# A change to a kernel

A Trainium2 kernel in raw Bass. Each change is traced through the code before it is run; then its result is given, and at the end why.

## The inputs

From the reference program:

~~~python
D_MODEL = 2048
BATCH = 1
SEQ = 256
DEPTH = 1
DEC_BATCH = 8
DEC_SEQ = 1
PAST_LEN = 2048
PAGE_SIZE = 128
HEAD_DIM = 128
HEADS_PER_GROUP = 4
ATT_GROUPS = ((128, 1), (512, 4), (2048, 16))
N_ATT_GROUPS = len(ATT_GROUPS)
N_ATT_HEADS = N_ATT_GROUPS * HEADS_PER_GROUP
ATT_WIDTH = N_ATT_HEADS * HEAD_DIM
ATT_OUT_WIDTH = HEADS_PER_GROUP * HEAD_DIM
ATT_SCALE = HEAD_DIM ** -0.5
ROPE_THETA = 10000.0
QBLOCK = 128
SSM_WIDTH = D_MODEL // 2
SSM_GROUP = 16
SSM_GROUPS = SSM_WIDTH // SSM_GROUP
SSM_STATE = 64
D_FF = ((8 * D_MODEL // 3 + 127) // 128) * 128
IN_WIDTH = 3 * ATT_WIDTH + SSM_WIDTH + 2 * D_MODEL
RMS_EPS = 1e-6
kernel_name = "dilated_attn_s5_gated_macaron_step"
~~~

The reference program's inputs, by name, type and shape:

~~~text
x_prompt: float32 [1, 256, 2048]
x_sample: float32 [8, 1, 2048]
cache_kv_w128: float32 [1, 8, 2, 128, 4, 128]
cache_kv_w512: float32 [1, 8, 2, 512, 4, 128]
cache_kv_w2048: float32 [1, 8, 2, 2048, 4, 128]
state_ssm_re: float32 [1, 8, 64, 64]
state_ssm_im: float32 [1, 8, 64, 64]
ffn1_norm: float32 [1, 2048]
ffn1_w_gate: float32 [1, 2048, 5504]
ffn1_w_up: float32 [1, 2048, 5504]
ffn1_w_down: float32 [1, 5504, 2048]
mix_norm: float32 [1, 2048]
w_in: float32 [1, 2048, 9728]
q_norm: float32 [1, 12, 128]
k_norm: float32 [1, 12, 128]
ssm_lambda_re: float32 [1, 64, 64]
ssm_lambda_im: float32 [1, 64, 64]
ssm_log_dt: float32 [1, 64]
ssm_b_re: float32 [1, 64, 64, 16]
ssm_b_im: float32 [1, 64, 64, 16]
ssm_c_re: float32 [1, 64, 16, 64]
ssm_c_im: float32 [1, 64, 16, 64]
ssm_d: float32 [1, 1024]
glu_w: float32 [1, 1024, 1024]
glu_b: float32 [1, 1024]
w_attn_branch: float32 [1, 512, 2048]
w_ssm_branch: float32 [1, 1024, 2048]
w_out: float32 [1, 2048, 2048]
ffn2_norm: float32 [1, 2048]
ffn2_w_gate: float32 [1, 2048, 5504]
ffn2_w_up: float32 [1, 2048, 5504]
ffn2_w_down: float32 [1, 5504, 2048]
~~~

## The kernel

This version passes the check below. Parts that the changes do not touch are left out, as marked.

~~~python
import numpy as np
import concourse.bass as bass
from concourse import mybir
D = 2048
P = 128
KD = D // P
NT = 256
NS = 8
T = NT + NS
FF = 5504
HD = 128
NSLOT = 4
# ... lines 13 to 19 left out
STEP = 4
NB = NT // STEP
# ... lines 22 to 27 left out
RING = 4
LEAD = 3
KS = 4
# ... lines 31 to 45 left out
V_NORM, V_HEAD, V_GLU, NV = (0, 16, 32), 48, 72, 80
# ... lines 47 to 60 left out
    for first, width, base in ((0, P, C_MASK0), (P, NT, C_MASK1)):
# ... lines 62 to 86 left out
def below(n, limit):
    return isinstance(n, int) and n < limit
def loop(eng, ph, body, peel=0, tail=0):
# ... lines 90 to 105 left out
def build_layer(nc, A, O):
    f32, f32r = mybir.dt.float32, mybir.dt.float32r
    ALU, ACT, AX = mybir.AluOpType, mybir.ActivationFunctionType, mybir.AxisListType
    PH, TOTAL = plan()
# ... lines 110 to 116 left out
    def tile(name, shape, dt=f32, at=None):
        if at is None:
            at = region(4 * int(np.prod(shape[1:])))
        return nc.alloc_sbuf_tensor_at(name, shape, dt, offset=at)
# ... lines 121 to 127 left out
    CH = 4 * KD * T
    raw = tile("raw", [P, RING, KS, 256])
    w_hi = tile("w_hi", [P, RING, KS, 256], f32r)
    w_lo = tile("w_lo", [P, RING, KS, 256], f32r)
    rstd = tile("rstd", [P, T])
    sd = tile("sd", [P, T])
    ident, mean_w, head_w, ones = (tile(n, [P, P]) for n in ("ident", "mean_w", "head_w", "ones"))
    vec = tile("vec", [P, NV])
    small = tile("small", [P, 4])
    eps_t, halfpi_t = small[:, 0:1], small[:, 1:2]
    RX = region(CH)
    x_t = tile("x_t", [P, KD, T], f32, RX)
# ... lines 140 to 142 left out
    RG = region(2 * CH)
    xg_hi, xg_lo = tiles(RG, 2 * CH, ("xg_hi", [P, KD, T], f32r), ("xg_lo", [P, KD, T], f32r))
    s_hi, s_lo, zs_v = tiles(RG, 2 * CH, ("s_hi", [P, SC, T], f32r), ("s_lo", [P, SC, T], f32r), ("zs_v", [P, SC, T]))
    y_rows = tile("y_rows", [P, 3, D], f32, RG)
    RA = region(2 * CH)
    act_hi, act_lo = tiles(RA, 2 * CH, ("act_hi", [P, KD, T], f32r), ("act_lo", [P, KD, T], f32r))
    x_rows = tile("x_rows", [P, 3, D], f32, RA)
    gates = tile("gates", [P, 2 * KD, T], f32, RA)
    masks, probs, probs_t, dec_p, dec_diag = tiles(
        RA + CH, CH, ("masks", [P, NG * (P + NT)]), ("probs", [P, NG * (P + NT)]),
# ... lines 153 to 158 stand in the diff
    RQ = region(8 * T)
    ssq = tile("ssq", [P, 2, T], f32, RQ)
    qb0 = tile("qb0", [P, NSLOT * HD], f32, RT + 32 * T)
    qb = [qb0, qb1]
    head_sd = tile("head_sd", [P, 2, T], f32, RQ)
    QKV = 4 * (2 * NH * T + 2 * NH * HD)
# ... lines 165 to 204 left out
    pa = nc.alloc_psum_tensor("pa", [P, 4, 512], f32)
    pb = nc.alloc_psum_tensor("pb", [P, 4, 512], f32)
    ssm_tab = nc.dram_tensor("ssm_tab", [SC, P, TB], f32).ap()
    q_dram = nc.dram_tensor("q_dram", [NG * NS, NSLOT * HD], f32).ap()
    kv_dram = nc.dram_tensor("kv_dram", [2, NG, NS, NSLOT * HD], f32).ap()
    x_dram = nc.dram_tensor("x_dram", [P, KD * T], f32).ap()
    y_dram = nc.dram_tensor("y_dram", [2, SC, P // 2, 4 * (NS + NB)], f32).ap()
    def sems(names):
# ... lines 213 to 220 stand in the diff
    gate_ready, silu_ready, hid_ready, acthi_ready, actlo_ready = sems("gate_ready silu_ready hid_ready acthi_ready actlo_ready")
    par_loaded, dt_loaded, dt_rows, prm_t, prm_ready, dt_ready = sems("par_loaded dt_loaded dt_rows prm_t prm_ready dt_ready")
    angles_ready, trig_ready, den_ready, inv_ready, step_done = sems("angles_ready trig_ready den_ready inv_ready step_done")
    tab_stored, e_stored, b_loaded, pre_ready, bb_done, bbt_ready, ca_ready, ca_im_ready, k_done, kbig_ready = sems(
        "tab_stored e_stored b_loaded pre_ready bb_done bbt_ready ca_ready ca_im_ready k_done kbig_ready")
    ca_step, k_step = sems("ca_step k_step")
    d_zero, lags_open = sems("d_zero lags_open")
    u_ready, u4_zero, u4_loaded, spilled, const_loaded = sems("u_ready u4_zero u4_loaded spilled const_loaded")
    head_sq, stat_done, head_sd_ready, head_inv, t1_ready, rot_ready, cos_ready, qk_ready = sems(
        "head_sq stat_done head_sd_ready head_inv t1_ready rot_ready cos_ready qk_ready")
    heads_t, rows_ready, rows_stored, v_new_ready, samples_t, samples_ready, qk_new_ready = sems(
# ... lines 232 to 235 left out
    prod_ready, sc_ready, kq_ready, ds_done, dmax_ready, dexp_ready, dec_step, diag_ready, dt_done, dec_ready = sems(
        "prod_ready sc_ready kq_ready ds_done dmax_ready dexp_ready dec_step diag_ready dt_done dec_ready")
    vs_ready, v_step, v_sum_ready, pv_done, pv_read = sems("vs_ready v_step v_sum_ready pv_done pv_read")
    s_done, sm_ready, sm_step, nmax_ready, exp_ready, inv_sum, pn_ready, p_t, pt_ready, att_done, att_read = sems(
        "s_done sm_ready sm_step nmax_ready exp_ready inv_sum pn_ready p_t pt_ready att_done att_read")
    tab_loaded = [nc.alloc_semaphore(f"tab_loaded{k}") for k in range(2)]
    xs_zero, su_done, sv_ready, zr_ready, zi_step, zr_step, scan_ready, xi_ready, xr_ready, y_done, y_read = sems(
        "xs_zero su_done sv_ready zr_ready zi_step zr_step scan_ready xi_ready xr_ready y_done y_read")
    y_stored, yt_loaded, yl_loaded, gelu_ready, zhi_ready, zlo_ready, sgl_ready, shi_ready, slo_ready = sems(
        "y_stored yt_loaded yl_loaded gelu_ready zhi_ready zlo_ready sgl_ready shi_ready slo_ready")
    xnew_step, st_t, st_rows_ready = sems("xnew_step st_t st_rows_ready")
    att_hi_ready, att_lo_ready, sig_ready, prod_s, m_ready, x_back = sems("att_hi_ready att_lo_ready sig_ready prod_s m_ready x_back")
    yt_ready, yrow_ready, stored = sems("yt_ready yrow_ready stored")
# ... lines 249 to 265 left out
    with block:
        @block.sync
        def _(sync):
            n_stored = [0]
            def put(ph, i, j, src, kt=KS, mt=256):
                slot, turn, n = ph.slab(i, j)
                if not below(n, RING):
                    sync.wait_ge(lo_ready, n - (RING - 1))
# ... lines 274 to 276 left out
                sync.dma_start(dst, src.rearrange("(k p) m -> p k m", p=P)).then_inc(slab_loaded[slot], 16)
# ... lines 278 to 284 left out
            def x_columns(k):
                part = slice(k * D // 4, (k + 1) * D // 4)
                sync.dma_start(x_rows[:, 0:2, part], A["x_prompt"][0].rearrange("(b p) d -> p b d", p=P)[:, :, part]).then_inc(rows_loaded[k], 16)
# ... lines 288 to 297 left out
            def ffn(f):
                wg, wu, wd = (A[f"ffn{f + 1}_w_{x}"][0] for x in ("gate", "up", "down"))
                for b in range(3):
                    up0 = 48 * (8 * b + 21 * f)
                    down0 = 32 * (4 * b + 8 * f)
                    def up(i, ph=PH[f"up{f}{b}"], b=b, up0=up0):
                        first = (f, b) == (0, 0) and below(i, 1)
# ... lines 305 to 328 left out
            for name, col0 in (("u", UOFF), ("q", 0), ("k", NH * HD), ("v", 2 * NH * HD), ("gates_a", GOFF)):
                ph = PH[name]
                for i in range(ph.iters):
                    for j in range(4):
# ... lines 333 to 341 left out
                        if q_slab == 0:
                            sync.wait_ge(slab_used, q_end("down02"))
                            sync.dma_start(masks[:], A["consts"][:, C_MASK0:NC]).then_inc(const_loaded, 16)
                            sync.wait_ge(tab_stored, 16 * 3 * SC)
                            sync.wait_ge(e_stored, 16 * SC)
                            sync.dma_start(cs[:].rearrange("p a t -> p (a t)"), A["consts"][:, 0:2 * T]).then_inc(const_loaded, 16)
                        if 8 <= q_slab < 32:
# ... lines 349 to 353 left out
                            s, col, part = (n // 4, NS, n // 4) if n < 16 else (0, 0, STEP) if n < 20 else (STEP - 1, NS + NB, STEP)
                            width = NB if n < 16 else NS
                            for g in range(2):
                                row, at = 32 * jj + 16 * g, 64 * (jj % 2) + 16 * s
                                sync.dma_start(u4[at:at + 16, 2 * (jj // 2) + g::4, col:col + width],
                                               u_t[row:row + 16, :, part * NB:part * NB + width]).then_inc(u4_loaded, 16)
                        if 0 <= v_slab - UNIT_LOAD < len(UNITS):
# ... lines 361 to 375 left out
                            sync.dma_start(qb[n % 2][:], q_dram[g * NS + b:g * NS + b + 1, :].to_broadcast([P, 512])).then_inc(qb_loaded[n % 2], 16)
# ... lines 377 to 383 left out
            def load_y(half, m):
                jj, g = m // 2, m % 2
                if m == 0:
                    sync.wait_ge(y_stored, 128 * half + 128)
                row, t = 32 * jj + 16 * g, 2 * (jj // 2) + g
                src = y_dram[jj % 2, 4 * half:4 * half + 4].rearrange("k (s c) (a n) -> c (k s) a n", s=STEP, a=4)[:, :, t, NS:NS + NB]
                sync.dma_start(yt_v[row:row + 16, 4 * half:4 * half + 4, :].rearrange("c k (s n) -> c (k s) n", s=STEP), src).then_inc(yt_loaded, 16)
# ... lines 391 to 455 left out
        def _(act):
            def split_hi(ph, i, j):
                slot, turn, n = ph.slab(i, j)
                if isinstance(n, int) and n >= TOTAL:
                    return
                act.wait_ge(slab_loaded[slot], 16 * turn + 16)
                if not below(n, RING):
                    act.wait_ge(slab_used, n - (RING - 1))
                act.activation(w_hi[:, slot], raw[:, slot], ACT.Copy).then_inc(hi_ready, 1)
            def split_x(c, odd, cnt, gain0, ready, count):
                act.wait_ge(ready, count)
                if not below(cnt, 2):
                    act.wait_ge(ssq_ready, cnt - 1)
                for u in range(2):
                    ins = act.activation(xg_hi[:, bass.ds(2 * c + u, 1), :], x_t[:, bass.ds(2 * c + u, 1), :],
                                         ACT.Copy, scale=vec[:, bass.ds(gain0 + 2 * c + u, 1)])
                ins.then_inc(xhi_ready, 1)
# ... lines 473 to 487 stand in the diff
            def ssm_params(i, j):
                if i == 2 and j == 2:
                    act.wait_ge(prm_t, 1)
                    act.activation(vec[:, KD:NV], pb[:, 1, P + KD:P + NV], ACT.Copy).then_inc(prm_ready, 1)
                    act.activation(prm[:], pb[:, 1, 0:P], ACT.Copy).then_inc(prm_ready, 1)
                    act.activation(x0_t[:].rearrange("p a b t -> p (a b t)"), pb[:, 2, :], ACT.Copy).then_inc(prm_ready, 1)
# ... lines 494 to 513 left out
            def ffn(f):
                names = [f"up{f}0", f"down{f}0", f"up{f}1", f"down{f}1", f"up{f}2", f"single{f}", f"down{f}2"]
                for nm in names:
                    ph = PH[nm]
                    if nm.startswith("down"):
                        kts = pair_slabs(nm)
                        def down(i):
                            for j in range(ph.slabs):
                                split_hi(ph, i, j + LEAD)
                                if nm in NORM_AFTER and j % len(kts) == len(kts) - 1:
                                    r, g = NORM_AFTER[nm], j // len(kts)
                                    c = i * ph.groups + g
                                    split_x(c, g % 2, 8 * r + c, V_NORM[r], evacuated, ph.group(i, g) + 1)
                        loop(act, ph, down, ph.iters if nm == LAST else 0)
                        continue
                    w = 1 if nm.startswith("single") else 2
                    half = ph.slabs // 2
                    def up(i):
                        h, tile0 = HID0[nm] + i, 10 if w == 1 else 2 * i
# ... lines 533 to 544 stand in the diff
                            if j == (6 if first else half - 1):
                                act.wait_ge(gate_ready, h + 1)
                                act.activation(silu_v[:, 0:w], gate_v[:, 0:w], ACT.Silu).then_inc(silu_ready, 1)
                            if nm == "up01":
                                store_table(i, j)
                            if nm == "up01" and j == 4:
# ... lines 551 to 554 left out
                                act.activation(bb_t[:], pb[:, 0, :], ACT.Copy)
                                for g in range(2):
                                    at = slice(64 * g, 64 * g + 64)
                                    ins = act.activation(c_t[at], pb[at, 1, 0:256].rearrange("p (a t g c) -> p a t g c", a=2, t=4, g=2)[:, :, :, g],
                                                         ACT.Copy)
                                ins.then_inc(bbt_ready, 1)
                            if j == ph.slabs - 1:
                                act.wait_ge(hid_ready, h + 1)
                                act.activation(act_hi[:, bass.ds(tile0, w), :], hid_v[:, 0:w], ACT.Copy).then_inc(acthi_ready, 1)
# ... lines 564 to 566 left out
            def head_sq_root(x, j):
# ... lines 568 to 572 left out
                if j == 3 and x < NH:
# ... lines 574 to 576 left out
                    act.activation(sq_v[:], gate_v[:], ACT.Square).then_inc(head_sq, 1)
            def head_rows(x, j):
                if j == 3:
                    for e in turned_pairs(x):
# ... lines 581 to 583 left out
                        if e >= 12:
                            act.activation(v_tok[:, :, 256 * (e - 12):256 * (e - 11)], rows, ACT.Copy).then_inc(rows_ready, 1)
# ... lines 586 to 589 left out
                        act.activation(k_rows[:, t0:2, c0:c0 + 256], rows[:, t0:2], ACT.Copy).then_inc(rows_ready, 1)
# ... lines 591 to 597 left out
                if (x, j) == (14, 1):
                    act.wait_ge(samples_t, 1)
                    act.activation(s_rows[0:SAMPLES, 0:2 * HD], pb[0:SAMPLES, 3, 0:2 * HD], ACT.Copy).then_inc(samples_ready, 1)
                if (x, j) == (18, 2):
                    act.wait_ge(samples_t, 2)
                    act.activation(s_rows[0:SAMPLES, 2 * HD:3 * HD], pb[0:SAMPLES, 3, 0:HD], ACT.Copy).then_inc(samples_ready, 1)
            def attention(i, j):
# ... lines 605 to 609 left out
                if i % 2 == 0 and j == 3:
                    act.wait_ge(inv_sum, h + 1)
                    act.activation(probs[:, 0:NG * P], probs[:, 0:NG * P], ACT.Copy, scale=stat[:, 6:7])
                    act.activation(probs[:, NG * P:], probs[:, NG * P:], ACT.Copy, scale=stat[:, 7:8]).then_inc(pn_ready, 1)
                if i % 2 == 1 and j == 1:
                    act.wait_ge(p_t, h + 1)
                    act.activation(probs_t[:, 0:8], pb[:, 0:2, :].rearrange("p a (b c) -> p (a b) c", b=4), ACT.Copy)
                    act.activation(probs_t[:, 8], pb[:, 2, 0:P], ACT.Copy).then_inc(pt_ready, 1)
                if i % 2 == 1 and j == 3:
                    act.wait_ge(att_done, h + 1)
                    act.activation(att_v[:, h, 0:NT], pb[:, 3, 0:NT], ACT.Copy).then_inc(att_read, 1)
                if i == 7 and j == 0:
# ... lines 622 to 624 left out
                    act.activation(att_hi[:, 0:3, 0:NT], att_v[:, 0:3, 0:NT], ACT.Copy).then_inc(att_hi_ready, 1)
# ... lines 626 to 629 left out
            def read_y(k):
# ... lines 631 to 633 left out
                act.activation(x_fin[:, :, bass.ds(4 * k, 4)], xs[:, :, :, NS + NB], ACT.Copy).then_inc(y_read, 1)
            def gates_b(i, ph=PH["gates_b"]):
                for j in range(8):
# ... lines 637 to 667 left out
                    if below(i, 1) and j == 0:
                        act.wait_ge(att_read, NSLOT)
                        act.activation(att_hi[:, 3, 0:NT], att_v[:, 3, 0:NT], ACT.Copy).then_inc(att_hi_ready, 1)
                    if isinstance(i, int) and i == ph.iters - 1 and j == 6:
                        act.wait_ge(pv_read, NS)
                        act.activation(att_hi[:, :, NT:T], att_v[:, :, NT:T], ACT.Copy).then_inc(att_hi_ready, 1)
            def sigmoid(c):
                act.activation(gates[:, bass.ds(c, 2), :], gates[:, bass.ds(c, 2), :], ACT.Sigmoid).then_inc(sig_ready, 1)
            def vec_load(k, sem):
                name, row, rows = VEC_LOADS[k]
                src = A[name][0]
# ... lines 679 to 681 left out
            def more_loads(c):
                if c == 2:
                    act.dma_start(log_dt[64:96, :], A["ssm_log_dt"][0].rearrange("(t g) -> t g", g=2)).then_inc(dt_loaded, 16)
                    for row, name in ((0, "ssm_lambda_re"), (32, "ssm_lambda_im")):
                        act.dma_start(prm_rows[row:row + 32, :], A[name][0].rearrange("(t g) s -> t (g s)", g=2)).then_inc(par_loaded, 16)
                if c in (3, 4):
                    for t in (2 * c - 6, 2 * c - 5):
                        for g in range(2):
                            src = A["ssm_d"][0].rearrange("(k t g c) -> t g k c", k=SC, t=4, g=2)[t, g]
                            act.dma_start(prm_rows[96 + SC * g:96 + SC * g + SC, 32 * t:32 * t + 32].rearrange("k (a c) -> k a c", a=2),
                                          src[:, None, :].to_broadcast([SC, 2, 16])).then_inc(par_loaded, 16)
                if c in (5, 6):
                    ri, name = c - 5, ("state_ssm_re", "state_ssm_im")[c - 5]
                    act.dma_start(x0_rows[:, ri], A[name][0].rearrange("(k b) (t g) s -> (b t) k (g s)", k=2, g=2)).then_inc(par_loaded, 16)
# ... lines 696 to 716 stand in the diff
                for i in range(ph.iters):
                    x = XQ.get(name, -99) + i
                    for j in range(4):
                        split_hi(ph, i, j + LEAD)
                        if name == "u" and i == 0 and j == 1:
                            root(1)
# ... lines 723 to 729 left out
            for i in range(2):
                for g in range(4):
# ... lines 732 to 734 left out
                    split_hi(PH["attn_branch"], i, g + LEAD)
# ... lines 736 to 740 left out
                    elif g in (1, 3):
# ... lines 742 to 747 left out
                        half = slice(4 * n, 4 * n + 4)
                        act.activation(zs_v[:, half, NT:T], ys_v[:, half], ACT.Gelu_apprx_tanh).then_inc(gelu_ready, 1)
                        act.activation(zs_v[:, half, 0:NT], yt_v[:, half], ACT.Gelu_apprx_tanh).then_inc(gelu_ready, 1)
                        act.wait_ge(gelu_ready, 2 * n + 2)
                        act.activation(zs_hi[:, half], zs_v[:, half], ACT.Copy).then_inc(zhi_ready, 1)
            def glu(i, ph=PH["glu"]):
                for j in range(4):
                    split_hi(ph, i, j + LEAD)
                    if j % 2 == 1:
# ... lines 757 to 765 left out
                        act.activation(s_hi[:, 2 * c:2 * c + 2], up_v[:], ACT.Copy).then_inc(shi_ready, 1)
                    if i == 1 and j == 0:
                        act.wait_ge(st_t, 1)
                        act.activation(st_rows[:, 0:4, :], pb[:, 0, :].rearrange("p (a b) -> p a b", a=4), ACT.Copy)
                        act.activation(st_rows[0:32, 4:6, :], pb[0:32, 1, 0:256].rearrange("p (a b) -> p a b", a=2),
                                       ACT.Copy).then_inc(st_rows_ready, 1)
            loop(act, PH["glu"], glu, 2)
            def merged_hi(c):
                act.wait_ge(m_ready, c + 1)
                act.activation(act_hi[:, bass.ds(2 * c, 2), :], hid_v[:], ACT.Copy).then_inc(acthi_ready, 1)
# ... lines 776 to 784 left out
            def w_out(i, ph=PH["w_out"]):
                for j in range(8):
                    split_hi(ph, i, j + LEAD)
                    if j % 4 == 3:
                        c = 2 * i + j // 4
                        split_x(c, j // 4, 16 + c, V_NORM[2], evacuated, ph.group(i, j // 4) + 1)
# ... lines 791 to 793 left out
        def _(dve):
            def split_lo(ph, i, j):
                slot, turn, n = ph.slab(i, j)
                if isinstance(n, int) and n >= TOTAL:
                    return
                dve.wait_ge(hi_ready, n + 1)
                dve.tensor_tensor(w_lo[:, slot], raw[:, slot], w_hi[:, slot].bitcast(f32), ALU.subtract).then_inc(lo_ready, 1)
            def split_x(c, cnt, gain0):
                dve.wait_ge(xhi_ready, cnt + 1)
                for u in range(2):
                    k = 2 * c + u
                    ins = dve.scalar_tensor_tensor(xg_lo[:, bass.ds(k, 1), :], x_t[:, bass.ds(k, 1), :],
                                                   vec[:, bass.ds(gain0 + k, 1)], xg_hi[:, bass.ds(k, 1), :].bitcast(f32),
                                                   ALU.mult, ALU.subtract)
# ... lines 808 to 821 stand in the diff
                return dve.tensor_tensor(out, pa[:, b:b + w, 0:T], rstd[:, None, :].to_broadcast([P, w, T]), ALU.mult)
            def root(r):
                dve.wait_ge(sd_ready, r + 1)
                dve.reciprocal(rstd[:], sd[:]).then_inc(rstd_ready, 1)
                dve.wait_ge(rstd_ready, r + 1)
            def residual(ph, i, g, j, scale):
# ... lines 828 to 830 left out
                dve.scalar_tensor_tensor(x_t[:, bass.ds(2 * c, 2), :], pa[:, b:b + 2, 0:T], scale,
                                         x_t[:, bass.ds(2 * c, 2), :], ALU.mult, ALU.add).then_inc(evacuated, 1)
                return c
            def ssm_table(i, j):
                if j == 5:
# ... lines 836 to 850 left out
                    dve.tensor_tensor(ca5[:, :, 0, 16:], ca_tmp[:, 0], ca_tmp[:, 1], ALU.subtract).then_inc(ca_ready, 1)
# ... lines 852 to 867 left out
            def ffn(f):
                for nm in [f"up{f}0", f"down{f}0", f"up{f}1", f"down{f}1", f"up{f}2", f"single{f}", f"down{f}2"]:
                    ph = PH[nm]
                    if nm.startswith("down"):
                        kts = pair_slabs(nm)
                        def down(i):
                            for j in range(ph.slabs):
                                split_lo(ph, i, j + LEAD)
# ... lines 876 to 879 left out
                                if j % len(kts) == len(kts) - 1:
                                    c = residual(ph, i, j // len(kts), j, 0.5)
                                    if nm in NORM_AFTER:
                                        split_x(c, 8 * NORM_AFTER[nm] + c, V_NORM[NORM_AFTER[nm]])
                        loop(dve, ph, down, ph.iters if nm == LAST else 0)
                        continue
                    w = 1 if nm.startswith("single") else 2
                    half = ph.slabs // 2
                    def up(i):
# ... lines 889 to 905 stand in the diff
                                dve.reciprocal(scr[:, 12], scr[:, 11]).then_inc(inv_ready, 1)
                            if nm == "up01":
                                ssm_table(i, j)
                            if j == (6 if first else half - 1):
                                b = 2 * ph.banks(i, 0)
                                dve.wait_ge(slab_used, ph.slab(i, j)[2] + 1)
                                dve.tensor_tensor(gate_v[:, 0:w], pa[:, b:b + w, 0:T], rstd[:, None, :].to_broadcast([P, w, T]),
# ... lines 913 to 915 left out
                            if j == ph.slabs - 1:
# ... lines 917 to 921 left out
                                dve.tensor_tensor(act_lo[:, bass.ds(tile0, w), :], hid_v[:, 0:w],
                                                  act_hi[:, bass.ds(tile0, w), :].bitcast(f32), ALU.subtract).then_inc(actlo_ready, 1)
# ... lines 924 to 928 left out
            def u_out(ph, i):
# ... lines 930 to 937 left out
                dve.tensor_tensor(u_t[:, 2 * i:2 * i + 2, NT:T], pa[:, b:b + 2, NT:T],
                                  rstd[:, None, NT:T].to_broadcast([P, 2, NS]), ALU.mult).then_inc(u_ready, 1)
# ... lines 940 to 949 left out
            def attention(i, j):
# ... lines 951 to 967 left out
                if i == 7 and j == 1:
                    dve.wait_ge(att_hi_ready, 1)
                    dve.tensor_tensor(att_lo[:, 0:3, 0:NT], att_v[:, 0:3, 0:NT], att_hi[:, 0:3, 0:NT].bitcast(f32),
                                      ALU.subtract).then_inc(att_lo_ready, 1)
# ... lines 972 to 997 left out
            def gates_b(i, ph=PH["gates_b"]):
                for j in range(8):
                    split_lo(ph, i, j + LEAD)
                    if j in (1, 4):
# ... lines 1002 to 1010 left out
                        dve.tensor_tensor(z_in[:, 1], d_tmp[:, 0], d_tmp[:, 1], ALU.subtract).then_inc(zi_step, 1)
# ... lines 1012 to 1036 left out
                    if below(i, 1) and j == 0:
                        dve.wait_ge(att_hi_ready, 2)
                        dve.tensor_tensor(att_lo[:, 3, 0:NT], att_v[:, 3, 0:NT], att_hi[:, 3, 0:NT].bitcast(f32),
                                          ALU.subtract).then_inc(att_lo_ready, 1)
                    if isinstance(i, int) and i == ph.iters - 1 and j == 6:
                        dve.wait_ge(att_hi_ready, 3)
                        dve.tensor_tensor(att_lo[:, :, NT:T], att_v[:, :, NT:T], att_hi[:, :, NT:T].bitcast(f32),
                                          ALU.subtract).then_inc(att_lo_ready, 1)
                    if j % 4 == 3:
# ... lines 1046 to 1048 left out
                        times_rstd(gates[:, bass.ds(KD + 4 * i + 2 * g, 2), :], ph, i, g, j).then_inc(evacuated, 1)
            dve.memset(prm_rows[96:P, :], 0.0).then_inc(d_zero, 1)
            dve.memset(eps_t, EPS)
            dve.memset(head_w[:], 1.0 / HD)
            dve.memset(ones[:], 1.0)
            dve.memset(mean_w[:], 1.0 / D).then_inc(const_ready, 1)
# ... lines 1055 to 1069 stand in the diff
                for i in range(ph.iters):
                    x = XQ.get(name, -99) + i
                    for j in range(4):
                        split_lo(ph, i, j + LEAD)
                        if name == "u" and i == 0 and j == 1:
                            root(1)
# ... lines 1076 to 1089 left out
                        elif j == 3:
# ... lines 1091 to 1095 left out
                            if name == "v":
                                dve.wait_ge(evacuated, pair_group(x) + 1)
                                dve.tensor_copy(v_new[:, i // 2, :, 2 * (i % 2):2 * (i % 2) + 2].rearrange("p b h -> p h b"), gate_v[:, :, NT:T]).then_inc(v_new_ready, 1)
            loop(dve, PH["gates_b"], gates_b, 1, 1)
            ph = PH["attn_branch"]
            for i in range(2):
                for g in range(4):
# ... lines 1103 to 1108 left out
                    if i == 1 and g in (1, 3):
                        half = slice(2 * g - 2, 2 * g + 2)
                        dve.wait_ge(zhi_ready, g // 2 + 1)
                        dve.tensor_tensor(zs_lo[:, half], zs_v[:, half], zs_hi[:, half].bitcast(f32), ALU.subtract).then_inc(zlo_ready, 1)
            ph = PH["glu"]
            for i in range(2):
                for j in range(4):
                    split_lo(ph, i, j + LEAD)
                    if j % 2 == 1:
# ... lines 1118 to 1123 left out
                        dve.tensor_tensor(s_lo[:, 2 * c:2 * c + 2], up_v[:], s_hi[:, 2 * c:2 * c + 2].bitcast(f32),
                                          ALU.subtract).then_inc(slo_ready, 1)
            def merged_lo(c):
                dve.wait_ge(acthi_ready, ACT0["ssm_branch"] + c + 1)
                dve.tensor_tensor(act_lo[:, bass.ds(2 * c, 2), :], hid_v[:], act_hi[:, bass.ds(2 * c, 2), :].bitcast(f32),
                                  ALU.subtract).then_inc(actlo_ready, 1)
            def ssm_branch(i, ph=PH["ssm_branch"]):
                for j in range(4):
# ... lines 1132 to 1134 left out
                    if j % 2 == 1:
# ... lines 1136 to 1141 left out
                        dve.tensor_tensor(up_v[:, :, 0:NT].rearrange("p u (c s) -> p u s c", s=STEP),
                                          pa[:, b:b + 2, 0:NT].rearrange("p u (s c) -> p u s c", s=STEP),
                                          sig[:, :, 0:NT].rearrange("p u (c s) -> p u s c", s=STEP), ALU.mult).then_inc(prod_s, 1)
                        dve.tensor_tensor(up_v[:, :, NT:T], pa[:, b:b + 2, NT:T], sig[:, :, NT:T], ALU.mult).then_inc(evacuated, 1)
# ... lines 1146 to 1161 left out
            rows_back(KD // 2 - 1)
        @block.tensor
        def _(pe):
            def tile_products(out, slot, kk, c, hi, lo, first, last, m0=None):
                if m0 is None:
                    m0 = P * c
                wh, wl = w_hi[:, slot, kk, m0:m0 + P], w_lo[:, slot, kk, m0:m0 + P]
                pe.matmul(out, wh, hi, start=first, stop=False)
                pe.matmul(out, wh, lo, start=False, stop=False)
                return pe.matmul(out, wl, hi, start=False, stop=last)
            def slab_products(ph, i, j, g, hi, lo, k0, kt, first, last):
                slot, turn, n = ph.slab(i, j)
                pe.wait_ge(lo_ready, n + 1)
                b = 2 * ph.banks(i, g)
                for c in range(2):
                    for kk in range(kt):
                        ins = tile_products(pa[:, b + c, 0:T], slot, kk, c, hi[:, k0 + kk, :], lo[:, k0 + kk, :],
# ... lines 1179 to 1187 stand in the diff
                ins.then_inc(slab_used, 1)
            def open_group(ph, i, g):
                q = ph.group(i, g)
                if not below(q, 2):
                    pe.wait_ge(evacuated, q - 1)
            def mean_square(r):
                if r == 0:
                    pe.wait_ge(x_ready, KD // 2)
                pe.wait_ge(ssq_ready, 8 * (r + 1))
# ... lines 1197 to 1218 stand in the diff
                if c:
                    pe.wait_ge(yrow_ready, c)
                for u in range(2):
                    for t in range(3):
                        n = P if t < 2 else NS
                        ins = pe.transpose(pb[0:n, t, u * P:(u + 1) * P], x_t[:, 2 * c + u, t * P:t * P + n], ident[:])
                ins.then_inc(yt_ready, 1)
            def ssm_setup(i, j):
                if i == 2 and j == 1:
                    pe.wait_ge(par_loaded, 16 * (12 + len(VEC_LOADS) - 1))
                    pe.wait_ge(dt_rows, 1)
                    pe.transpose(pb[:, 1, 0:P], prm_rows[:], ident[:])
                    pe.transpose(pb[:, 1, P:P + NV], vec_rows[0:NV, :], ident[0:NV, 0:NV])
                    for ri in range(2):
                        for blk in range(2):
                            ins = pe.transpose(pb[:, 2, (2 * ri + blk) * P:(2 * ri + blk + 1) * P], x0_rows[:, ri, blk, :], ident[:])
# ... lines 1235 to 1264 left out
            def ffn(f):
                xn = 2 * f
                for nm in [f"up{f}0", f"down{f}0", f"up{f}1", f"down{f}1", f"up{f}2", f"single{f}", f"down{f}2"]:
# ... lines 1268 to 1280 left out
                    elif nm.startswith("single"):
                        for j in range(4):
# ... lines 1283 to 1286 left out
                            pe.wait_ge(lo_ready, n + 1)
                            for kk in range(8):
                                k = kh * 8 + kk
                                ins = tile_products(pa[:, 2 * ph.banks(0, g), 0:T], slot, kk // 2, 0, xg_hi[:, k, :], xg_lo[:, k, :],
                                                    k == 0, k == KD - 1, m0=P * (kk % 2))
                            ins.then_inc(slab_used, 1)
                    else:
                        def up(i):
                            first = nm == "up00" and below(i, 1)
                            for j in range(8):
                                g, s = (j % 2, j // 2) if first else (j // 4, j % 4)
                                if s == 0:
                                    open_group(ph, i, g)
                                if g == 0:
                                    pe.wait_ge(xlo_ready, 8 * xn + 2 * s + (1 if first and j == 0 else 2))
                                if first and j == 0:
                                    first_products(ph)
                                else:
                                    slab_products(ph, i, j, g, xg_hi, xg_lo, KS * s, KS, s == 0, s == 3)
# ... lines 1306 to 1312 stand in the diff
                                if nm == "up01":
                                    ssm_table(i, j)
                        loop(pe, ph, up, 3 if nm == "up00" else 1 if nm in ("up10", "up01") else 0)
            def head_stats(x):
                pe.wait_ge(head_sq, x)
                pe.wait_ge(*((sd_ready, 2) if x == 1 else (head_sd_ready, x - 1)))
# ... lines 1319 to 1321 left out
            def heads_to_rows(x, j):
# ... lines 1323 to 1342 left out
                if (x, j) == (18, 2):
                    pe.wait_ge(v_new_ready, 6)
                    pe.wait_ge(samples_ready, 1)
                    pe.transpose(pb[0:SAMPLES, 3, 0:HD], v_new[:].rearrange("p g b h -> p (g b h)"), ident[:]).then_inc(samples_t, 1)
# ... lines 1347 to 1417 left out
            def gates_b(i, ph=PH["gates_b"]):
                for j in range(8):
# ... lines 1420 to 1424 left out
                    if j in (1, 4):
# ... lines 1426 to 1432 left out
                        for m in range(4):
                            for half, g in ((0, 0), (1, 1), (0, 1), (1, 0)):
                                at, c0 = slice(64 * half, 64 * half + 64), TB_B + m * P + 64 * g
                                ins = pe.matmul(pb[64 * g:64 * g + 64, half, m * (NS + NB):(m + 1) * (NS + NB)], tab[h][at, c0:c0 + 64],
# ... lines 1437 to 1448 left out
                        ins.then_inc(pv_done, 1)
            def keep_warm(n):
                for _ in range(n):
                    pe.transpose(pa[:, 3, 0:P], ident[:], ident[:])
            pe.wait_ge(const_ready, 2)
# ... lines 1454 to 1463 stand in the diff
                for i in range(ph.iters):
                    x = XQ.get(name, -99) + i
                    open_group(ph, i, 0)
                    for j in range(4):
                        if name == "u":
                            pe.wait_ge(xlo_ready, 8 + 2 * j + 2)
                        slab_products(ph, i, j, 0, xg_hi, xg_lo, KS * j, KS, j == 0, j == 3)
# ... lines 1471 to 1522 left out
        def _(pool):
            def squares(r, after):
# ... lines 1525 to 1528 left out
                for c in range(8):
                    pool.wait_ge(sq_ready, 8 * r + c + 1)
                    if c:
                        pool.wait_ge(ssq_ready, 8 * r + c)
                    pool.tensor_tensor(ssq[:], ssq[:], squares_v[c % 2][:], ALU.add).then_inc(ssq_ready, 1)
# ... lines 1534 to 1607 left out
            def half_b(i, step):
# ... lines 1609 to 1616 left out
                pool.tensor_copy(c_cur[:], c_in[:, :, i, None, :].to_broadcast([P, 2, 2, 64])).then_inc(pre_ready, 1)
            def c_im(i, step):
# ... lines 1619 to 1625 left out
                pool.tensor_tensor(ca5[:, :, 1, 16:], im_tmp[:, 0], im_tmp[:, 1], ALU.subtract).then_inc(ca_im_ready, 1)
            pool.memset(ident[:], 0.0).then_inc(ssq_zero, 1)
            pool.wait_ge(ssq_zero, 1)
            pool.affine_select(out=ident[:], in_=ident[:], compare_op=ALU.not_equal, fill=1.0,
                               base=0, pattern=[[-1, P]], channel_multiplier=1).then_inc(const_ready, 1)
            squares(0, lambda c: None)
            for ri, name in enumerate(("ssm_b_re", "ssm_b_im")):
                pool.dma_start(b_in[:, ri], A[name][0].rearrange("(t g) p c -> (g p) t c", g=2)).then_inc(b_loaded, 16)
            for ri, name in enumerate(("ssm_c_re", "ssm_c_im")):
                pool.dma_start(c_in[:, ri], A[name][0].rearrange("(k q) c p -> (q c) k p", k=SC)).then_inc(b_loaded, 16)
# ... lines 1636 to 1642 left out
            def spill(c):
                pool.wait_ge(evacuated, PH["down02"].group0 + c + 1)
                pool.dma_start(x_dram[:, 2 * c * T:(2 * c + 2) * T], x_t[:, 2 * c:2 * c + 2, :].rearrange("p a t -> p (a t)")).then_inc(spilled, 16)
            squares(1, spill)
            pool.wait_ge(spilled, 16 * KD // 2)
            pool.wait_ge(xlo_ready, KD)
# ... lines 1649 to 1699 left out
            def gates_b(i):
                for h in range(2):
# ... lines 1702 to 1722 left out
                    pool.tensor_tensor(xs[:, 0, :, NS + 1:NS + 1 + NB], p_tmp[:, 0].rearrange("p (t c) -> p t c", t=4),
                                       p_tmp[:, 1].rearrange("p (t c) -> p t c", t=4), ALU.subtract).then_inc(xr_ready, 1)
# ... lines 1725 to 1743 left out
            pool.dma_start(x_t[:].rearrange("p a t -> p (a t)"), x_dram).then_inc(x_back, 16)
# ... lines 1745 to 1770 left out
~~~

## The check

Each version is built for the chip and then run in the instruction-level simulator with its race detector on. The run must end, and the outputs must be finite and agree with the reference within bounds. A version can fail by a data race, a semaphore race, a deadlock, NaN or inf, wrong values, a read of memory that it has not written, or a refusal by the build. The simulator fills memory that was never written with NaN and refuses most reads of bytes that still belong to an earlier tile. The race detector takes semaphore waits and drains, with what follows from them, as order. Queue order serves between TensorE's matmuls and transposes, except in the row-tile case below; on another engine it does not order a compute instruction's write after an earlier compute instruction's read, whatever the distance. It also counts as data races, when nothing orders them, two engines on one PSUM bank and 32-partition quadrant, reads included; two matmuls from different row tiles of one tiling mode into one bank and quadrant; and two Pool instructions in which different Q7 cores both read or both write the same 16 partitions, the cores being counted from each operand's start partition. A wait on an engine's compute instruction covers its earlier compute instructions. Most reads of SBUF or PSUM bytes last written under another tensor's name are refused, padding included.

## Change 1, to the kernel above

~~~diff
--- before.py
+++ after.py
@@ -153,6 +153,7 @@
         ("probs_t", [P, 9, P]), ("dec_p", [NS * NSLOT, NG * P + NG]), ("dec_diag", [NS * NSLOT, NG, NS * NSLOT]))
     RT = region(5 * 8 * T)
     gate_v, up_v, silu_v, hid_v, sq_v = tiles(RT, 40 * T, *((n, [P, 2, T]) for n in ("gate_v", "up_v", "silu_v", "hid_v", "sq_v")))
+    xs_g = tile("xs_g", [P, KD, NS], f32, RT)
     prod = [tile(f"prod{k}", [P, NSLOT, HD], f32, RT + 8 * T * (k + 1)) for k in range(2)]
     squares_v = [sq_v, hid_v]
     att_hi, att_lo = tiles(RT + 8 * T, 32 * T, ("att_hi", [P, NSLOT, T], f32r), ("att_lo", [P, NSLOT, T], f32r))
@@ -213,8 +214,9 @@
         return [nc.alloc_semaphore(n) for n in names.split()]
     slab_loaded = [nc.alloc_semaphore(f"slab_loaded{k}") for k in range(RING)]
     hi_ready, lo_ready, slab_used, evacuated = sems("hi_ready lo_ready slab_used evacuated")
-    const_ready, samples_loaded, samples_rest, vec_loaded, vec_t, vec_ready, rows_t, x_ready = sems(
-        "const_ready samples_loaded samples_rest vec_loaded vec_t vec_ready rows_t x_ready")
+    const_ready, samples_loaded, vec_loaded, vec_t, vec_ready, rows_t, x_ready = sems(
+        "const_ready samples_loaded vec_loaded vec_t vec_ready rows_t x_ready")
+    w0_hi, w0_lo, xs_t, xs_ready, xs_hi = sems("w0_hi w0_lo xs_t xs_ready xs_hi")
     rows_loaded = [nc.alloc_semaphore(f"rows_loaded{k}") for k in range(4)]
     sq_ready, ssq_ready, ssq_zero, xhi_ready, xlo_ready = sems("sq_ready ssq_ready ssq_zero xhi_ready xlo_ready")
     mean_ready, sd_ready, rstd_ready = sems("mean_ready sd_ready rstd_ready")
@@ -473,15 +475,22 @@
                 act.activation(squares_v[odd][:], x_t[:, bass.ds(2 * c, 2), :], ACT.Square).then_inc(sq_ready, 1)
             def first_hi(c):
                 act.wait_ge(rows_t, c + 1)
+                b = 2 * (c % 2)
                 for u in range(2):
                     k = 2 * c + u
-                    ins = act.activation(xg_hi[:, k:k + 1, :], pb[:, k:k + 1, 0:T], ACT.Copy, scale=vec[:, k:k + 1])
+                    ins = act.activation(xg_hi[:, k, 0:NT], pb[:, b + u, 0:NT], ACT.Copy, scale=vec[:, k:k + 1])
                 ins.then_inc(xhi_ready, 1)
-            def first_rest(c):
-                b = 2 * c
-                act.wait_ge(xlo_ready, c + 1)
-                act.activation(squares_v[c][:], pb[:, b:b + 2, 0:T], ACT.Square).then_inc(sq_ready, 1)
-                act.activation(x_t[:, b:b + 2, :], pb[:, b:b + 2, 0:T], ACT.Copy).then_inc(x_ready, 1)
+            def first_square(c):
+                act.wait_ge(x_ready, c + 1)
+                if c >= 2:
+                    act.wait_ge(ssq_ready, c - 1)
+                act.activation(squares_v[c % 2][:], x_t[:, 2 * c:2 * c + 2, :], ACT.Square).then_inc(sq_ready, 1)
+            def sample_hi():
+                act.wait_ge(xs_ready, 1)
+                act.activation(xg_hi[:, :, NT:T], xs_g[:], ACT.Copy).then_inc(xs_hi, 1)
+            def first_split_hi(half, ready):
+                part = slice(2 * half, 2 * half + 2)
+                act.activation(w_hi[:, 0, part], raw[:, 0, part], ACT.Copy).then_inc(ready, 1)
             def root(r):
                 act.wait_ge(mean_ready, r + 1)
                 act.activation(sd[:], pb[:, 0, 0:T], ACT.Sqrt, bias=eps_t).then_inc(sd_ready, 1)
@@ -533,12 +542,15 @@
                         for j in range(ph.slabs):
                             split_hi(ph, i, j + LEAD)
                             first = nm == "up00" and below(i, 1)
+                            if first and j < 3:
+                                first_square(2 * j + 2)
+                                first_square(2 * j + 3)
                             if first and j < 2:
-                                for c in (2 * j + 4, 2 * j + 5):
-                                    split_x(c, c % 2, c, V_NORM[0], x_ready, c + 1)
+                                first_hi(2 * j + 4)
+                                first_hi(2 * j + 5)
                             if nm == "up00" and below(i, 2) and not first and j < 6:
                                 more_loads(j + 2)
-                            if j == (4 if first else 1) and below(i, 1) and nm in ("up00", "up10"):
+                            if j == (5 if first else 1) and below(i, 1) and nm in ("up00", "up10"):
                                 root(2 * f)
                             if below(i, 3) and nm == "up00":
                                 ssm_params(i, j)
@@ -696,21 +708,23 @@
                 if 3 <= c < 8:
                     vec_load(c - 2, par_loaded)
             vec_load(0, vec_loaded)
-            act.dma_start(x_rows[0:NS, 2, 0:D // 4], A["x_sample"][:, 0, 0:D // 4]).then_inc(samples_loaded, 16)
-            act.dma_start(x_rows[0:NS, 2, D // 4:D], A["x_sample"][:, 0, D // 4:D]).then_inc(samples_rest, 16)
+            act.dma_start(x_rows[:, 2, 0:P], A["x_sample"][:, 0].rearrange("b (k p) -> (b k) p", p=P)).then_inc(samples_loaded, 16)
             act.wait_ge(const_ready, 2)
             act.wait_ge(d_zero, 1)
             act.activation(small[:, 2:3], eps_t, ACT.Copy)
-            split_hi(PH["up00"], 0, 0)
             act.wait_ge(vec_ready, 1)
+            sample_hi()
             first_hi(0)
+            act.wait_ge(slab_loaded[0], 16)
+            first_split_hi(0, w0_hi)
             first_hi(1)
-            first_rest(0)
+            first_split_hi(1, hi_ready)
             split_hi(PH["up00"], 0, 1)
-            first_rest(1)
+            first_square(0)
+            first_square(1)
             split_hi(PH["up00"], 0, 2)
-            for c in (2, 3):
-                split_x(c, c % 2, c, V_NORM[0], x_ready, c + 1)
+            first_hi(2)
+            first_hi(3)
             ffn(0)
             for name in ("u", "q", "k", "v", "gates_a"):
                 ph = PH[name]
@@ -808,14 +822,26 @@
                 ins.then_inc(xlo_ready, 1)
             def first_lo(c):
                 dve.wait_ge(xhi_ready, c + 1)
+                b = 2 * (c % 2)
                 for u in range(2):
                     k = 2 * c + u
-                    ins = dve.scalar_tensor_tensor(xg_lo[:, k:k + 1, :], pb[:, k:k + 1, 0:T], vec[:, k:k + 1],
-                                                   xg_hi[:, k:k + 1, :].bitcast(f32), ALU.mult, ALU.subtract)
+                    ins = dve.scalar_tensor_tensor(xg_lo[:, k, 0:NT], pb[:, b + u, 0:NT], vec[:, k:k + 1],
+                                                   xg_hi[:, k, 0:NT].bitcast(f32), ALU.mult, ALU.subtract)
                 ins.then_inc(xlo_ready, 1)
             def x_out(c):
-                dve.wait_ge(rows_t, c + 1)
-                dve.tensor_copy(x_t[:, 2 * c:2 * c + 2, :], pb[:, 2 * (c % 2):2 * (c % 2) + 2, 0:T]).then_inc(x_ready, 1)
+                dve.wait_ge(xhi_ready, c + 1)
+                dve.tensor_copy(x_t[:, 2 * c:2 * c + 2, 0:NT], pb[:, 2 * (c % 2):2 * (c % 2) + 2, 0:NT]).then_inc(x_ready, 1)
+            def samples_in():
+                dve.wait_ge(xs_t, 1)
+                xs_p = pa[:, 2, 0:P].rearrange("p (b k) -> p k b", b=NS)
+                dve.tensor_tensor(xs_g[:], xs_p, vec[:, 0:KD, None].to_broadcast([P, KD, NS]), ALU.mult).then_inc(xs_ready, 1)
+                dve.tensor_copy(x_t[:, :, NT:T], xs_p)
+                dve.wait_ge(xs_hi, 1)
+                dve.tensor_tensor(xg_lo[:, :, NT:T], xs_g[:], xg_hi[:, :, NT:T].bitcast(f32), ALU.subtract)
+            def first_split_lo(half, ready, n, done):
+                part = slice(2 * half, 2 * half + 2)
+                dve.wait_ge(ready, n)
+                dve.tensor_tensor(w_lo[:, 0, part], raw[:, 0, part], w_hi[:, 0, part].bitcast(f32), ALU.subtract).then_inc(done, 1)
             def times_rstd(out, ph, i, g, j, w=2):
                 b = 2 * ph.banks(i, g)
                 dve.wait_ge(slab_used, ph.slab(i, j)[2] + 1)
@@ -889,17 +915,16 @@
                         h, a, tile0 = HID0[nm] + i, ACT0[nm] + i, 10 if w == 1 else 2 * i
                         first = nm == "up00" and below(i, 1)
                         for j in range(ph.slabs):
+                            split_lo(ph, i, j + LEAD)
                             if first and j < 2:
-                                x_out(2 * j + 4)
-                                x_out(2 * j + 5)
-                            split_lo(ph, i, j + LEAD)
-                            if first and j < 4:
-                                split_x(j + 4, j + 4, V_NORM[0])
+                                for c in (2 * j + 4, 2 * j + 5):
+                                    first_lo(c)
+                                    x_out(c)
                             if nm == "up00" and below(i, 2) and not first and j == 6:
                                 dve.wait_ge(dt_loaded, 16)
                                 dve.tensor_copy(prm_rows[64:96, :].rearrange("p (g s) -> p g s", g=2),
                                                 log_dt[64:96, :, None].to_broadcast([32, 2, 64])).then_inc(dt_rows, 1)
-                            if j == (4 if first else 1) and below(i, 1) and nm in ("up00", "up10"):
+                            if j == (5 if first else 1) and below(i, 1) and nm in ("up00", "up10"):
                                 root(2 * f)
                             if nm == "up00" and not below(i, 2) and below(i, 3) and j == 7:
                                 dve.wait_ge(den_ready, 1)
@@ -1055,15 +1080,18 @@
             dve.wait_ge(vec_t, 1)
             dve.tensor_copy(vec[:, 0:KD], pb[:, 3, 0:KD]).then_inc(vec_ready, 1)
             dve.wait_ge(vec_ready, 1)
-            split_lo(PH["up00"], 0, 0)
+            samples_in()
             first_lo(0)
+            first_split_lo(0, w0_hi, 1, w0_lo)
             first_lo(1)
+            first_split_lo(1, hi_ready, 1, lo_ready)
             split_lo(PH["up00"], 0, 1)
+            x_out(0)
+            x_out(1)
             split_lo(PH["up00"], 0, 2)
-            x_out(2)
-            x_out(3)
-            split_x(2, 2, V_NORM[0])
-            split_x(3, 3, V_NORM[0])
+            for c in (2, 3):
+                first_lo(c)
+                x_out(c)
             ffn(0)
             for name in ("u", "q", "k", "v", "gates_a"):
                 ph = PH[name]
@@ -1179,9 +1207,9 @@
                                             first and kk == 0, last and kk == kt - 1)
                 ins.then_inc(slab_used, 1)
             def first_products(ph):
-                pe.wait_ge(lo_ready, 1)
                 for half in range(2):
                     pe.wait_ge(xlo_ready, half + 1)
+                    pe.wait_ge((w0_lo, lo_ready)[half], 1)
                     for c in range(2):
                         for kk in (2 * half, 2 * half + 1):
                             ins = tile_products(pa[:, c, 0:T], 0, kk, c, xg_hi[:, kk, :], xg_lo[:, kk, :], kk == 0, False)
@@ -1197,22 +1225,17 @@
                 pe.matmul(pb[:, 0, 0:T], mean_w[:], ssq[:, 0, :], start=True, stop=False)
                 pe.matmul(pb[:, 0, 0:T], mean_w[:], ssq[:, 1, :], start=False, stop=True).then_inc(mean_ready, 1)
             def turn_in(c):
-                if c == 0:
-                    pe.wait_ge(samples_loaded, 16)
                 if c == 1:
                     pe.wait_ge(vec_ready, 1)
                 if c % 2 == 0:
                     pe.wait_ge(rows_loaded[c // 2], 16)
-                if c == 2:
-                    pe.wait_ge(samples_rest, 16)
-                    pe.wait_ge(xlo_ready, 2)
                 if c >= 2:
-                    pe.wait_ge(x_ready, 2 if c < 4 else c - 1)
+                    pe.wait_ge(x_ready, c - 1)
+                    pe.wait_ge(xlo_ready, c - 1)
                 for u in range(2):
                     k, bank = 2 * c + u, 2 * (c % 2) + u
                     for t in range(2):
-                        pe.transpose(pb[:, bank, t * P:(t + 1) * P], x_rows[:, t, k * P:(k + 1) * P], ident[:])
-                    ins = pe.transpose(pb[:, bank, 2 * P:T], x_rows[0:NS, 2, k * P:(k + 1) * P], ident[0:NS, 0:NS])
+                        ins = pe.transpose(pb[:, bank, t * P:(t + 1) * P], x_rows[:, t, k * P:(k + 1) * P], ident[:])
                 ins.then_inc(rows_t, 1)
             def turn_back(c):
                 pe.wait_ge(evacuated, PH[LAST].group0 + c + 1)
@@ -1306,7 +1329,7 @@
                                 if first and j < 3:
                                     turn_in(2 * j + 2)
                                     turn_in(2 * j + 3)
-                                if j == (4 if first else 2) and below(i, 1) and nm in ("up00", "up10"):
+                                if j == (5 if first else 2) and below(i, 1) and nm in ("up00", "up10"):
                                     mean_square(xn)
                                 if nm == "up00" and below(i, 3):
                                     ssm_setup(i, j)
@@ -1454,10 +1477,12 @@
             keep_warm(8)
             pe.wait_ge(vec_loaded, 16)
             pe.transpose(pb[:, 3, 0:KD], vec_rows[0:KD, :], ident[0:KD, 0:KD]).then_inc(vec_t, 1)
-            keep_warm(4)
+            keep_warm(8)
+            pe.wait_ge(samples_loaded, 16)
+            pe.transpose(pa[:, 2, 0:P], x_rows[:, 2, 0:P], ident[:]).then_inc(xs_t, 1)
             for c in range(2):
                 turn_in(c)
-            keep_warm(6)
+            keep_warm(9)
             ffn(0)
             for name in ("u", "q", "k", "v", "gates_a"):
                 ph = PH[name]
~~~

### Trace

1. Hunks.
- H1: new tile `xs_g` [P, 16, 8] at RT, 512 bytes over `gate_v`.
- H2: `samples_rest` dropped; `w0_hi w0_lo xs_t xs_ready xs_hi` added.
- H3: ACT `first_hi` reads pb banks `2*(c%2)+u`, columns 0:256; `first_rest` replaced by `first_square` (reads `x_t`); `sample_hi`, `first_split_hi` new.
- H4: ACT up00 trip 0: `first_square(2..7)`, `first_hi(4..7)`, root at j=5.
- H5: one sample DMA into `x_rows[:, 2, 0:P]`; new ACT prologue.
- H6: DVE `first_lo`, `x_out` (now waits `xhi_ready`), `samples_in` (pa bank 2), `first_split_lo`.
- H7: DVE trip 0: `first_lo`, `x_out` for c=4..7 after `split_lo`; root at j=5.
- H8: DVE prologue.
- H9: `first_products` waits `w0_lo`, `lo_ready` per half.
- H10: `turn_in` waits `x_ready`, `xlo_ready` at c-1; sample transpose gone.
- H11: `mean_square` at j=5.
- H12: PE sample transpose into `pa[:, 2, 0:P]`, more `keep_warm` (pa bank 3).

2. Shapes. The DMA gives row b*16+k, 8*16 = 128 partitions of 128 elements; b steps 2048 = 16*128, so `(b k)` merges. After the transpose, column b*16+k; `"p (b k) -> p k b", b=NS` yields [P,16,8], matching `xs_g` and `x_t[:, :, NT:T]`. The multiply has one PSUM tensor input. `xg_hi` and `xg_lo` are still written by ACT Copy and DVE subtract. All operands are legal.

3. Queue orders.
- PE: vecT, xsT, T0, T1, first_products, T2, T3, j1, T4, T5, j2, T6, T7, j3, j4, j5, mean.
- ACT: sample_hi, H0, wh0a, H1, wh0b, sh1, S0, S1, sh2, H2, H3; j0: sh3, S2, S3, H4, H5; j1: sh4, S4, S5, H6, H7; j2: sh5, S6, S7.
- DVE: vec copy, samples_in, L0, wl0a, L1, wl0b, sl1, X0, X1, sl2, L2, X2, L3, X3; j0: sl3, L4, X4, L5, X5; j1: sl4, L6, X6, L7, X7; j2: sl5.

4. Is there a cycle? first_products needs L0, wl0a, L1, wl0b, all reachable. T2 waits `x_ready>=1`, `xlo_ready>=1`; T3 waits 2 and 2; X0, X1 need only sl1 and H0, H1. H2 needs T2, behind S1 (`x_ready>=2`). PE j1 (g=1, s=0) needs `lo_ready>=2`, given by sl1. T4 needs X2, T5 needs X3. ACT S2 waits `x_ready>=3`, `ssq_ready>=1`; S3 waits 4 and 2, and Pool supplies these after S0, S1. PE j2 (s=1) waits `xlo_ready>=4` (L3). T6 needs X4, behind sl3 and H4. ACT sh4 waits `slab_used>=1`, sh5 `>=2`. PE j3 needs sl3; j4 needs `xlo_ready>=6` and `lo_ready>=5` (sl4); j5 needs sl5, which follows X7. S7 waits `x_ready>=8`, `ssq_ready>=6`. mean waits 8 and 8. ACT's j3, j4, j5 `split_hi` wait `slab_used>=3,4,5`, met before PE's j5. DVE `root(0)` at j5 follows sl8 (sh8 after PE j4) and precedes the j=6 use of `rstd`. No cycle forms.

5. Counts. `hi_ready` gets one increment for slab 0 (wh0b), `lo_ready` one (wl0b); `xhi_ready`, `xlo_ready`, `x_ready`, `sq_ready` each reach 8 from one engine, in index order. Totals equal the earlier ones, so later constants hold.

6. pb banks between PE, ACT and DVE. Could H(c) on ACT overlap a DVE read of the same bank? L(c) and X(c) wait `xhi_ready>=c+1`, so they follow H(c). T(c+2) waits X(c), L(c), and H(c+2) waits `rows_t>=c+3`. H(c+1) uses the other pair. The squares no longer touch PSUM. For bank 3: the vec copy precedes T1 by `pe.wait_ge(vec_ready, 1)`. mean writes pb bank 0 after `x_ready>=8`, which covers X6, L6 and through them H6. The alternation is fully chained.

7. pa bank 2. xsT writes, `samples_in` reads twice after `dve.wait_ge(xs_t, 1)`. The next write is PE j1 if `ph.banks(0, 1)` is 1 (its body is left out; `first_products` uses banks 0 and 1). It waits `lo_ready>=2`, a later DVE instruction, which covers both reads. `start=True` on the first matmul resets the bits. `keep_warm` writes bank 3, unread until group 1 finishes.

8. `xs_g`. DVE writes it, incrementing `xs_ready`; ACT reads after that wait. DVE's own read follows `dve.wait_ge(xs_hi, 1)`, which follows `xs_ready`, so the same-engine read is ordered. Reuse as `gate_v` at j=6: the write waits `slab_used` for slab 6, whose PE work follows `xlo_ready>=1` (L0, after the `xs_g` reads on DVE and after `xs_hi`). `gate_v` is written before it is read under its name.

9. Sample columns of `xg_hi`, `xg_lo`, `x_t`. `xg_lo[:, :, NT:T]` and the `x_t` copy carry no increment, but L0 and X0 come later on DVE; PE waits `xlo_ready>=1` and S0 waits `x_ready>=1`, and a wait on an engine's compute instruction covers its earlier compute instructions. `xg_hi[:, :, NT:T]` precedes H0 on ACT. L0 writes columns 0:256, disjoint from 256:264. `vec` reads follow `vec_ready` on both engines. Every element of the 264 columns is written before S(c) or a matmul reads it.

10. Halved slab 0. wh0a follows `act.wait_ge(slab_loaded[0], 16)`; wl0a waits `w0_hi`, wl0b waits `hi_ready>=1`. Half 0 of `first_products` reads kk 0, 1 after `w0_lo`; half 1 reads kk 2, 3 after `lo_ready>=1`. Refilling `raw` slot 0 waits `lo_ready>=1`, which covers wl0a and both ACT halves. If the left-out slab-0 load counts differently, that was already so: the old wait was `16*turn+16` = 16.

11. `squares_v`. S(c) rewrites buffer c%2 after `ssq_ready>=c-1`: S2 needs Pool's add 0, S7 add 5 (count 6). Pool waits `sq_ready>=c+1`. Buffer 1 is `hid_v`; its DVE write at j=7 follows DVE root, which follows mean and `ssq_ready>=8`.

12. Removed waits. `samples_rest` went with its DMA; `samples_loaded` moved to xsT. The old DVE `split_x` read of `x_t` is gone. `x_rows` (RA) is later overwritten by `act_hi` at j=7 after `hid_ready`, downstream of PE j7 and so of all transposes. `x_rows[:, 2, P:]` is unwritten and no printed line reads it. ssm work on pb sits at i=2; the conditions in the left-out lines 494 to 513 are not printed.

13. Is anything of `x_t` read by DVE later without a wait on X(c)? `residual` comes after waits on PE groups that follow mean, which waited `x_ready>=8`. Ordered.

14. Weighing. No fault was found in order, counts, shapes or first reads. The riskiest new access is DVE's read of `pa[:, 2, 0:P]` against PE's group-1 matmul into the same bank, closed by `pe.wait_ge(lo_ready, n + 1)` with n=1; next is the pb pair reuse, closed by `pe.wait_ge(x_ready, c - 1)`. The version is expected to pass.

Verdict before the run: it passes the check (chance of passing: 80 in 100).

### Result

The version passed the check. It also gave the right result on a Trainium2 chip.

## Why change 1 passed

A near version failed with a data race:

~~~text
PsumBankConflict: PSUM bank conflict (core 0): DVE READ(pb) and the earlier Activation READ(pb) both use PSUM bank 4, partitions 0-31, and nothing orders them: the earlier instruction is Activation instruction #15 and engine DVE is only synchronized with Activation instructions through #14.
Prior Instruction I-2344 : ACT Activation wait:S[rows_t]>=3 out=[dt.float32r@xg_hi_64_set+1056:[[4224, 128], [1, 256]]] in=[dt.float32@pb_set:[[2048, 128], [1, 256]], 0, dt.float32@vec_58_set+4:[[80, 128], [1, 1]], 0] func=ActivationFunctionType.Copy 
[cut]
~~~

From that version to this one:

~~~diff
--- before.py
+++ after.py
@@ -830,5 +830,5 @@
                 ins.then_inc(xlo_ready, 1)
             def x_out(c):
-                dve.wait_ge(rows_t, c + 1)
+                dve.wait_ge(xhi_ready, c + 1)
                 dve.tensor_copy(x_t[:, 2 * c:2 * c + 2, 0:NT], pb[:, 2 * (c % 2):2 * (c % 2) + 2, 0:NT]).then_inc(x_ready, 1)
             def samples_in():
@@ -919,6 +919,6 @@
                             if first and j < 2:
                                 for c in (2 * j + 4, 2 * j + 5):
+                                    first_lo(c)
                                     x_out(c)
-                                    first_lo(c)
                             if nm == "up00" and below(i, 2) and not first and j == 6:
                                 dve.wait_ge(dt_loaded, 16)
@@ -1091,6 +1091,6 @@
             split_lo(PH["up00"], 0, 2)
             for c in (2, 3):
+                first_lo(c)
                 x_out(c)
-                first_lo(c)
             ffn(0)
             for name in ("u", "q", "k", "v", "gates_a"):
~~~

The exposed place is the pair of `pb` banks `2 * (c % 2) + u`, which ACT and DVE both read: `first_hi(c)` on ACT, `first_lo(c)` and `x_out(c)` on DVE. The check counts two engines on one bank and quadrant as a race, reads included. The Trainium skill's page "PSUM — Partial Sum Buffer" reports a ScalarE read against a VectorE read as a collision on trn2, with mostly wrong data for the readers.

Here every DVE read of chunk c follows `dve.wait_ge(xhi_ready, c + 1)`, which both `first_lo` and `x_out` now carry, and `xhi_ready` rises on the last activation of `first_hi(c)`. The rewrite by `turn_in(c)` waits `x_ready` and `xlo_ready` at `c - 1`, which is both DVE readers of chunk c-2.

In the near version `x_out` waited `dve.wait_ge(rows_t, c + 1)` and stood before `first_lo(c)`. For c=2 the copy and `first_hi(2)` were both released by `rows_t>=3`. I-2344 is that ACT read: it waits `rows_t>=3` and scales by `vec` column 4 = 2*2. Its input is `pb_set` with no offset, so the message's bank 4 is `pb[:, 0]`. The DVE instruction is cut from the message, but the code leaves only `x_out(2)`: `first_lo(0)` and `x_out(0)` precede `turn_in(2)`, and `first_lo(2)`, with all that follows it on the queue, stands behind `xhi_ready>=3`. For c=0 and 1, `first_lo(c)` already came first. Either the reorder or the new wait alone should close it (not run).

The trace in hindsight. Step 6 decided it: "L(c) and X(c) wait `xhi_ready>=c+1`, so they follow H(c)", the order the near version lacked.

Step 4 is short in one claim: "X0, X1 need only sl1 and H0, H1". On the DVE queue sl1, and so X0 and X1, stand behind `samples_in`, L0, wl0a, L1 and wl0b, which wait `xs_t`, `xs_hi`, `xhi_ready`, `w0_hi` and `hi_ready`; none of these depends on T2, so no cycle forms.

Step 7 took `ph.banks(0, 1)` as 1 without its body. Steps 10, 11, 12 and 13 leaned on left-out lines (the slab-0 load, the write of `hid_v`, the ssm conditions, the waits in `residual`). The pass shows that none of these hid a fault that the check reports.

To carry over. When a change makes both ScalarE and VectorE read the same PSUM bank, check that something orders one reader after the other, such as a wait on the other's semaphore or a chain of waits through another engine. Both waiting on the TensorE producer leaves the two reads unordered.
